# A change to a kernel

A Trainium2 kernel in raw Bass. Each change is traced through the code before it is run; then its result is given, and at the end why.

## The inputs

From the reference program:

~~~python
D_MODEL = 1024
BATCH = 1
SEQ = 256
DEPTH = 2
GMLP_GROUPS = 8
GMLP_GROUP_DIM = 64
GMLP_WIDTH = GMLP_GROUPS * GMLP_GROUP_DIM
CHUNK = 128
MLA_HEADS = 8
QK_NOPE_DIM = 64
QK_ROPE_DIM = 32
V_HEAD_DIM = 64
Q_LORA_RANK = 384
KV_LORA_RANK = 256
QK_HEAD_DIM = QK_NOPE_DIM + QK_ROPE_DIM
MLA_WIDTH = MLA_HEADS * V_HEAD_DIM
ROPE_THETA = 10000.0
Q_BLOCK = 128
IN_SPLITS = (
    GMLP_WIDTH,
    2 * GMLP_WIDTH,
    2 * GMLP_WIDTH + Q_LORA_RANK,
    2 * GMLP_WIDTH + Q_LORA_RANK + KV_LORA_RANK,
    2 * GMLP_WIDTH + Q_LORA_RANK + KV_LORA_RANK + QK_ROPE_DIM,
    2 * GMLP_WIDTH + Q_LORA_RANK + KV_LORA_RANK + QK_ROPE_DIM + D_MODEL,
)
IN_TOTAL = 2 * GMLP_WIDTH + Q_LORA_RANK + KV_LORA_RANK + QK_ROPE_DIM + 2 * D_MODEL
DENSE_FF = 2752
N_EXPERTS = 8
TOP_K = 2
EXPERT_FF = 3584
MOE_BLOCK = 128
N_DENSE = (DEPTH + 1) // 2
N_MOE = DEPTH // 2
EPS = 1e-6
kernel_name = "hybrid_gmlp_mla_moe_block"
_drawn_inputs = setup_inputs
def setup_inputs(seed: int = 0) -> dict:
    key = jax.random.key(seed)
    ks = iter(jax.random.split(key, 32))
    L, D = DEPTH, D_MODEL
    def nrm(shape, scale):
        return jax.random.normal(next(ks), shape, jnp.float32) * scale
    return {
        "x": nrm((BATCH, SEQ, D), 1.0),
        "c": nrm((BATCH, D), 1.0),
        "positions": jnp.broadcast_to(jnp.arange(SEQ, dtype=jnp.int32)[None, :], (BATCH, SEQ)),
        "ada_w": nrm((L, D, 6 * D), D ** -0.5),
        "ada_b": nrm((L, 6 * D), 0.02),
        "norm_mix_pre": 1.0 + nrm((L, D), 0.05),
        "norm_mix_post": 1.0 + nrm((L, D), 0.05),
        "norm_ffn_pre": 1.0 + nrm((L, D), 0.05),
        "norm_ffn_post": 1.0 + nrm((L, D), 0.05),
        "w_in": nrm((L, D, IN_TOTAL), D ** -0.5),
        "gmlp_ln_g": 1.0 + nrm((L, GMLP_WIDTH), 0.05),
        "gmlp_ln_b": nrm((L, GMLP_WIDTH), 0.02),
        "gmlp_ws": nrm((L, GMLP_GROUPS, CHUNK, CHUNK), CHUNK ** -0.5),
        "gmlp_bs": 1.0 + nrm((L, GMLP_GROUPS, CHUNK), 0.02),
        "mla_q_norm": 1.0 + nrm((L, Q_LORA_RANK), 0.05),
        "mla_w_uq": nrm((L, Q_LORA_RANK, MLA_HEADS * QK_HEAD_DIM), Q_LORA_RANK ** -0.5),
        "mla_kv_norm": 1.0 + nrm((L, KV_LORA_RANK), 0.05),
        "mla_w_ukv": nrm((L, KV_LORA_RANK, MLA_HEADS * (QK_NOPE_DIM + V_HEAD_DIM)), KV_LORA_RANK ** -0.5),
        "w_branch_a": nrm((L, GMLP_WIDTH, D), GMLP_WIDTH ** -0.5),
        "w_branch_b": nrm((L, MLA_WIDTH, D), MLA_WIDTH ** -0.5),
        "w_out": nrm((L, D, D), D ** -0.5),
        "ffn_w_gate": nrm((N_DENSE, D, DENSE_FF), D ** -0.5),
        "ffn_w_up": nrm((N_DENSE, D, DENSE_FF), D ** -0.5),
        "ffn_w_down": nrm((N_DENSE, DENSE_FF, D), DENSE_FF ** -0.5),
        "moe_router": nrm((N_MOE, D, N_EXPERTS), D ** -0.5),
        "moe_router_bias": nrm((N_MOE, N_EXPERTS), 0.01),
        "moe_w1": nrm((N_MOE, N_EXPERTS, D, EXPERT_FF), D ** -0.5),
        "moe_w3": nrm((N_MOE, N_EXPERTS, D, EXPERT_FF), D ** -0.5),
        "moe_w2": nrm((N_MOE, N_EXPERTS, EXPERT_FF, D), EXPERT_FF ** -0.5),
    }
def setup_inputs(seed=0):
    import zlib
    import numpy as np
    out = dict(_drawn_inputs(seed))
    spreads = {}
    factors = {'mla_q_norm': 5.888, 'gmlp_ln_b': 2.67}
    for name, (base, spread) in spreads.items():
        noise = np.random.default_rng([zlib.crc32(name.encode()), seed]).standard_normal(out[name].shape)
        drawn = base * np.exp(spread * noise) if base else spread * noise
        out[name] = __import__('jax').numpy.asarray(drawn.astype(out[name].dtype))
    for name, factor in factors.items():
        out[name] = (out[name] * factor).astype(out[name].dtype)
    return out
~~~

## The kernel

This version passes the check below. Parts that the changes do not touch are left out, as marked.

~~~python
from contextlib import ExitStack
import numpy as np
import concourse.bass as bass
from concourse import mybir
P = 128
D = 1024
SEQ = 256
T = SEQ // P
K = D // P
L = 2
GROUPS, GDIM = 8, 64
GW = GROUPS * GDIM
HEADS, NOPE, ROPE, VD = 8, 64, 32, 64
# ... lines 14 to 17 left out
HALF = ROPE // 2
THETA = 10000.0
FF_DENSE = 2752
FT = (FF_DENSE + P - 1) // P
FG = FT // 2
LASTROW = (FT * P - FF_DENSE)
EXPERTS = 8
FF_EXP = 3584
GRP = 512
NG = FF_EXP // GRP
SPARE = 3
ITEMS = EXPERTS + SPARE
CH = 2048
NRAW, NSPLIT = 7, 3
PER_ITEM = 6 * NG
# ... lines 33 to 38 stand in the diff
ALU = mybir.AluOpType
ACT = mybir.ActivationFunctionType
AX = mybir.AxisListType.X
SH_M, SC_M, G_M, SH_F, SC_F, G_F = range(6)
COL_C = 0
# ... lines 44 to 68 left out
WEIGHTS = mixer_chunks(0) + ffn_chunks() + mixer_chunks(1)
CHUNK = {name: s for s, (name, _, _, _) in enumerate(WEIGHTS)}
NW = len(WEIGHTS)
# ... lines 72 to 95 left out
def spot(kind, g, half=1, first=False):
    if kind == "w2":
        c = 6 * (g + 1) + 4 + half
    else:
        c = 6 * g + (0 if kind == "w1" else 2) + half
    return c if first and c < 4 else c - 2
# ... lines 102 to 115 left out
def build(nc, A, out):
    with ExitStack() as ctx:
        def sb(name, shape, dt=f32):
            return ctx.enter_context(nc.sbuf_tensor(name, shape, dt))
        def sem(name):
            return ctx.enter_context(nc.semaphore(name))
        raw = sb("raw", [P, NRAW, CH])
        hi = sb("hi", [P, NSPLIT, CH], f32r)
        lo = sb("lo", [P, NSPLIT, CH], f32r)
        x = sb("x_tok", [P, T, D])
        r2 = sb("r2", [P, T * D])
        r3 = sb("r3", [P, T * D])
        r4 = sb("r4", [P, 4 * 512])
        r5 = sb("r5", [P, T * HEADS * VD])
        r6 = sb("r6", [P, 2 * HEADS * SEQ])
        r7 = sb("r7", [P, D])
        gate_m = sb("gate_m", [P, D])
        acc = sb("ada_acc", [P, D])
        hTh, hTl = (sb(n, [P, K, SEQ], f32r) for n in ("hT_hi", "hT_lo"))
        bTh, bTl = (sb(n, [P, K, SEQ], f32r) for n in ("bT_hi", "bT_lo"))
        cols = sb("cols", [P, COLS])
        cact = sb("silu_c", [P, K])
        AB = sb("scale_shift", [P, 2 * L, 2, K])
        ident = sb("ident", [P, P])
        ones = sb("ones", [P, P])
        before = sb("before", [P, P])
        mask = sb("mask", [P, 2 * P])
        slots = sb("slots", [P, P])
        pos_i, posf = sb("pos_i", [P, T], i32), sb("posf", [P, T])
        inv = sb("inv_freq", [P, HALF])
        cosT, sinT = (sb(n, [P, T, HALF]) for n in ("cos", "sin"))
        ms, rstd = sb("mean_sq", [P, 4]), sb("rstd", [P, 4])
        bn, mv = sb("bn", [P, T, 6]), sb("mean_var", [P, T, 2])
        small = sb("small", [P, 4])
        warm = sb("warm", [P, 1])
        mx, nmx = sb("mx", [P, 6, 4]), sb("neg_max", [P, 6, 4])
        psum_p, rinv = sb("sum_p", [P, 6, 4]), sb("rinv", [P, T, HEADS])
        rope_t = sb("rope_t", [P, 2, T * HALF])
        lt_mask = sb("lt_mask", [P, EXPERTS, EXPERTS])
        spare_no = sb("spare_no", [P, SPARE, EXPERTS])
# ... lines 156 to 162 stand in the diff
        v_g = r2[:, 0:T * GW].rearrange("p (t d) -> p t d", t=T)
        u_g = r2[:, T * GW:2 * T * GW].rearrange("p (t d) -> p t d", t=T)
        scratch = r3[:, 0:T * D].rearrange("p (t d) -> p t d", t=T)
        hf = r3[:, 0:K * SEQ].rearrange("p (k s) -> p k s", k=K)
        NQ = T * (HEADS + 1) * QKD
        qk = r3[:, 0:NQ].rearrange("p (t h d) -> p t h d", t=T, h=HEADS + 1)
        k_tok = r4[:, 0:T * HEADS * QKD].rearrange("p (t h d) -> p t h d", t=T, h=HEADS)
        pT = r3[:, 0:4 * 512].rearrange("p (u s) -> p u s", u=4)
        lat = r4[:, 0:T * LATC * P].rearrange("p (t d) -> p t d", t=T)
        S = r4[:, :].rearrange("p (u s) -> p u s", u=4)
        v_tok = r5[:, :].rearrange("p (t d) -> p t d", t=T)
        qT = r6[0:QKD, 0:HEADS * SEQ].rearrange("p (h s) -> p h s", h=HEADS)
        kT = r6[0:QKD, HEADS * SEQ:2 * HEADS * SEQ].rearrange("p (h s) -> p h s", h=HEADS)
        ln_g, ln_b = r6[:, HEADS * SEQ:HEADS * SEQ + GW], r6[:, HEADS * SEQ + GW:HEADS * SEQ + 2 * GW]
# ... lines 177 to 186 stand in the diff
        def col(at, n=1):
            return cols[:, at:at + n]
        consts_in, small_in = sem("consts_in"), sem("small_in")
        x_in = sem("x_in")
        raw_full = [sem(f"raw_full{i}") for i in range(NRAW)]
        hi_done = sem("hi_done")
        raw_done = sem("raw_done")
        used = sem("used")
        ws_in, ln_in, post_m_in, post_f_in = (sem(n) for n in ("ws_in", "ln_in", "post_m_in", "post_f_in"))
        pool_setup, ws_masked = sem("pool_setup"), sem("ws_masked")
        cact_ready = sem("cact_ready")
        ada_acc, ada_full, ada_used = sem("ada_acc"), sem("ada_full"), sem("ada_used")
        ang_ready, rope_ready = sem("ang_ready"), sem("rope_ready")
        var_ready, rstd_ready = sem("var_ready"), sem("rstd_ready")
        sq_done, diag_ready, xt_full = (sem(n) for n in ("sq_done", "diag_ready", "xt_full"))
        hf_ready, hth_ready, ht_ready = sem("hf_ready"), sem("hth_ready"), sem("ht_ready")
        lat_copied, vu_done, lat_ready, latT_full = (sem(n) for n in ("lat_copied", "vu_done", "lat_ready", "latT_full"))
        latTh_ready, latT_ready = sem("latTh_ready"), sem("latT_ready")
        attn_copied, qk_ready = sem("attn_copied"), sem("qk_ready")
        qT_full, kT_full, qT_copied, kT_copied = (sem(n) for n in ("qT_full", "kT_full", "qT_copied", "kT_copied"))
        vn_ready, z_full, uz_ready = sem("vn_ready"), sem("z_full"), sem("uz_ready")
        sc_full, s_ready, nmx_ready, p_ready = (sem(n) for n in ("sc_full", "s_ready", "nmx_ready", "p_ready"))
        pT_full, pT_copied, o_full, o_ready = (sem(n) for n in ("pT_full", "pT_copied", "o_full", "o_ready"))
        brT_full, brTh_ready, brT_ready = sem("brT_full"), sem("brTh_ready"), sem("brT_ready")
        sig_done, mg_done, mth_ready, mt_ready = (sem(n) for n in ("sig_done", "mg_done", "mth_ready", "mt_ready"))
        y_full, x_done, sum_ready = sem("y_full"), sem("x_done"), sem("sum_ready")
        silu_done, hb_done, hbh_ready, hb_ready = (sem(n) for n in ("silu_done", "hb_done", "hbh_ready", "hb_ready"))
        router_full, ex_in, ex_done, sel_ready, count_full, pos_ready, gates_ready, route_ready = (
            sem(n) for n in ("router_full", "ex_in", "ex_done", "sel_ready", "count_full", "pos_ready", "gates_ready",
                             "route_ready"))
# ... lines 217 to 224 stand in the diff
        def _(sp):
            sp.dma_start(cols[:, :], A["cols"]).then_inc(consts_in, 16)
            for r, (kind, n, q) in enumerate(STREAM):
                if r >= NRAW:
                    sp.wait_ge(raw_done, r - NRAW + 1)
                if kind == "ada":
# ... lines 231 to 238 left out
            def item_loads(i, chunks, expert):
                for c, kind, g, half, before_ in chunks:
                    sp.wait_ge(raw_done, i * PER_ITEM + (NR + c - NRAW + 1))
                    e = expert - 1 if before_ else expert
                    src = A["moe_" + kind]
                    src = src[e, g, half] if isinstance(e, int) else \
                        src[bass.ds(e, 1), g, half, :, :].rearrange("e p n -> p (e n)")
# ... lines 246 to 252 left out
            spare = sp.value_load(info[0:1, ITEMS:ITEMS + 1], min_val=0, max_val=SPARE)
            with sp.If(spare > 0):
                with sp.Fori(EXPERTS, ITEMS) as i:
                    with sp.If(i < spare + EXPERTS):
                        expert = sp.value_load(info[0:1, bass.ds(i, 1)], min_val=0, max_val=EXPERTS - 1)
# ... lines 258 to 263 left out
        def _(pool):
# ... lines 265 to 271 left out
            def load_post(dst, name, l, s):
                pool.dma_start(dst[:, :], A[name][l:l + 1].to_broadcast([P, D])).then_inc(s, 16)
            def mask_ws(l):
                pool.wait_ge(ws_in, 16 * (l + 1))
                pool.affine_select(out=ws, in_=ws, compare_op=ALU.is_ge, fill=0.0, base=0,
                                   pattern=[[0, GROUPS], [1, P]], channel_multiplier=-1).then_inc(ws_masked, 1)
            pool.memset(warm[:, :], 1.0).then_inc(p_step, 1)
            pool.memset(ident[:, :], 0.0).then_inc(p_step, 1)
            pool.memset(ones[:, :], 1.0).then_inc(p_step, 1)
            pool.memset(before[:, :], 1.0).then_inc(p_step, 1)
            pool.memset(mask[:, :], 0.0).then_inc(p_step, 1)
            pool.memset(lt_mask[:, :, :], 1.0).then_inc(p_step, 1)
            for j in range(SPARE):
                pool.memset(spare_no[:, j, :], float(j)).then_inc(p_step, 1)
            for f in range(HALF):
                value = float(np.float32(1.0) / np.float32(THETA) ** np.float32(2.0 * f / ROPE))
# ... lines 288 to 294 stand in the diff
                               pattern=[[1, P]], channel_multiplier=-1).then_inc(pool_setup, 1)
            pool.affine_select(out=mask[:, P:2 * P], in_=mask[:, P:2 * P], compare_op=ALU.is_ge, fill=NEG, base=0,
                               pattern=[[-1, P]], channel_multiplier=1).then_inc(pool_setup, 1)
            pool.affine_select(out=lt_mask[:, :, :], in_=lt_mask[:, :, :], compare_op=ALU.is_gt, fill=0.0, base=0,
                               pattern=[[1, EXPERTS], [-1, EXPERTS]], channel_multiplier=0).then_inc(pool_setup, 1)
            pool.tensor_copy(slots[:, :], slots_i).then_inc(pool_setup, 1)
            pool.tensor_copy(eidx[:, :], eidx_i).then_inc(pool_setup, 1)
            def link(ins):
# ... lines 303 to 315 stand in the diff
                m = pool.tensor_scalar(ang[:, t, :], inv[:, :], posf[:, t:t + 1], None, ALU.mult)
            link(m)
            for dst, quarter in ((cosT, 0.25), (sinT, 0.0)):
                r, turn = (rope_t[:, z, 0:T * HALF].rearrange("p (t d) -> p t d", t=T) for z in range(2))
                link(pool.tensor_scalar(dst[:, :, :], ang[:, :, :], 1.0 / TWO_PI, quarter, ALU.mult, ALU.add))
                link(pool.tensor_scalar(dst[:, :, :], dst[:, :, :], BIG, None, ALU.add))
                link(pool.tensor_scalar(dst[:, :, :], dst[:, :, :], -BIG, None, ALU.add))
                for c, src in ((C1, ang[:, :, :]), (C2, r), (C3, r)):
                    link(pool.tensor_scalar(turn, dst[:, :, :], -c, None, ALU.mult))
                    link(pool.tensor_tensor(r, src, turn, ALU.add))
                link(pool.tensor_scalar(r, r, quarter * TWO_PI, LIMIT, ALU.add, ALU.min))
# ... lines 327 to 339 left out
            pool.wait_ge(x_done, 2 * T)
            load_ws(1)
            load_ln(1)
            mask_ws(1)
# ... lines 344 to 350 stand in the diff
            def hi_part(s):
                r = RAW_OF["w", s, 0]
                e = WEIGHTS[s][3]
                act.wait_ge(raw_full[r % NRAW], 16 * (r // NRAW + 1))
                if s >= NSPLIT:
                    act.wait_ge(used, s - NSPLIT + 1)
                act.activation(hi[:, s % NSPLIT, 0:e], raw[:, r % NRAW, 0:e], ACT.Copy).then_inc(hi_done, 1)
            def upto(name, ahead=2):
                while done[0] < min(CHUNK[name] + ahead + 1, NW):
                    hi_part(done[0])
                    done[0] += 1
            def need(name):
                act.wait_ge(used, CHUNK[name] + 1)
            def item_hi(i, lo_c, hi_c):
                for c in range(lo_c, hi_c):
                    slot, s = (NR + c) % NRAW, (NW + c) % NSPLIT
                    act.wait_ge(raw_full[slot], i * (16 * PER_ITEM // NRAW) + 16 * ((NR + c) // NRAW + 1))
                    act.wait_ge(used, i * PER_ITEM + (NW + c - NSPLIT + 1))
                    act.activation(hi[:, s, :], raw[:, slot, :], ACT.Copy).then_inc(hi_done, 1)
            roots, xs = [0], [0]
            def root(n, at=0):
                roots[0] += 1
                act.wait_ge(var_ready, roots[0])
                act.activation(rstd[:, at:at + n], ms[:, at:at + n], ACT.Sqrt).then_inc(rstd_ready, 1)
            def square(src, t, at):
                act.activation(scratch[:, t, :].rearrange("p (c s) -> p c s", c=2), src, ACT.Square, scale=D ** -0.5,
# ... lines 377 to 398 left out
            act.wait_ge(p_step, 1)
# ... lines 400 to 405 left out
            def mixer(l):
# ... lines 407 to 424 left out
                for kk in range(LATC):
                    act.wait_ge(latT_full, 3 * l + kk // 2 + 1)
                    at = COL_QN + l * QC + kk if kk < QC else COL_KVN + l * KC + kk - QC
                    act.activation(bTh[:, kk, :], ps[:, [5, 6, 0][kk // 2], (kk % 2) * SEQ:(kk % 2 + 1) * SEQ],
                                   ACT.Identity, scale=col(at)).then_inc(latTh_ready, 1)
# ... lines 430 to 493 left out
            def ffn():
                h_hi(1)
                for j in range(FG):
                    upto(f"fu{j}")
                    need(f"fu{j}")
                    for i in (2 * j, 2 * j + 1):
                        if i >= 4:
                            act.wait_ge(hb_ready, i - 3)
                        act.activation(r4[:, (i % 4) * SEQ:(i % 4 + 1) * SEQ], ps[:, i % 3, 0:SEQ], ACT.Silu).then_inc(silu_done, 1)
                    for i in (2 * j, 2 * j + 1):
                        act.wait_ge(hb_done, i + 1)
                        if i >= K:
                            act.wait_ge(used, CHUNK[f"fd{(i - K) // 2}"] + 1)
                        act.activation(bTh[:, i % K, :], r4[:, (i % 4) * SEQ:(i % 4 + 1) * SEQ], ACT.Copy).then_inc(hbh_ready, 1)
# ... lines 508 to 518 left out
            act.activation(r4[:, 1024:1024 + T * EXPERTS], r4[:, 1024:1024 + T * EXPERTS], ACT.Exp).then_inc(ex_done, 1)
            def gather_hi(i, par, h):
                act.wait_ge(m_xf, i * 2 + h + 1)
                act.activation(hTh[:, 4 * h:4 * h + 4, par * P:(par + 1) * P],
                               r3[:, 512 * h:512 * h + 512].rearrange("p (k s) -> p k s", k=4), ACT.Copy).then_inc(m_xh, 1)
            def hidden_hi(i, g):
                act.wait_ge(m_t, i * NG + g + 1)
                act.activation(bTh[:, 0:4, 0:P], ps[:, 6, :].rearrange("p (c s) -> p c s", c=4), ACT.Copy).then_inc(m_hh, 1)
# ... lines 527 to 532 stand in the diff
                        gather_hi(i, par, h)
                    if not ahead:
                        item_hi(i, 0, 2)
                at = [(3 if ahead else 2) if first else 0]
                def upto_c(c):
                    item_hi(i, at[0], c + 1)
                    at[0] = max(at[0], c + 1)
                for g in range(NG):
# ... lines 541 to 547 stand in the diff
                    if g:
# ... lines 549 to 556 stand in the diff
                        gather_hi(i + 1, 1 - par, g - (NG - 2))
# ... lines 558 to 563 stand in the diff
                item(j * 2 + 1, 1, False, True)
                item(j * 2 + 2, 0, False, True)
            item(EXPERTS - 1, 1, False, False)
            drain(EXPERTS - 1)
            act.wait_ge(route_ready, 1)
            spare = act.value_load(info[0:1, ITEMS:ITEMS + 1], min_val=0, max_val=SPARE)
# ... lines 570 to 576 left out
            for t in range(T):
                square(y_exp[:, t, :].rearrange("p (c s) -> p c s", c=2), t, t)
                root(1, t)
        @block.vector
        def _(dve):
            steps = [0]
            def link(ins):
                steps[0] += 1
                ins.then_inc(v_step, 1)
                dve.wait_ge(v_step, steps[0])
            done, sums, gates = [0], [0], [0]
            def acc_of(a):
                return r5 if a == 1 else acc
# ... lines 590 to 614 left out
            def ada_use(a, half):
# ... lines 616 to 619 left out
                if v in (G_M, G_F):
# ... lines 621 to 623 left out
                    dve.tensor_tensor(g, ps[:, 7, :], g, ALU.mult).then_inc(ada_used, 1)
# ... lines 625 to 628 left out
                dve.tensor_tensor(what, ps[:, 7, 0:K], bias, ALU.add).then_inc(ada_used, 1)
# ... lines 630 to 656 left out
            def item_lo(i, lo_c, hi_c):
                for c in range(lo_c, hi_c):
                    slot, s = (NR + c) % NRAW, (NW + c) % NSPLIT
                    dve.wait_ge(hi_done, i * PER_ITEM + (NW + c + 1))
# ... lines 661 to 668 left out
            def diagonal(t):
                dve.tensor_scalar(diag[:, t, :], ident[:, :], rstd[:, T + t:T + t + 1], None, ALU.mult).then_inc(diag_ready, 1)
# ... lines 671 to 703 left out
            def residual(n, t):
                dve.scalar_tensor_tensor(x[:, t, :], y_sb[:, t, :], rstd[:, t:t + 1], x[:, t, :], ALU.mult, ALU.add).then_inc(x_done, 1)
# ... lines 706 to 723 left out
            def mixer(l):
# ... lines 725 to 738 left out
                for kk in range(LATC):
                    dve.wait_ge(latTh_ready, LATC * l + min(kk - kk % 2 + 2, LATC))
                    at = COL_QN + l * QC + kk if kk < QC else COL_KVN + l * KC + kk - QC
                    dve.scalar_tensor_tensor(bTl[:, kk, :], ps[:, [5, 6, 0][kk // 2], (kk % 2) * SEQ:(kk % 2 + 1) * SEQ],
                                             col(at), bTh[:, kk, :].bitcast(f32), ALU.mult, ALU.subtract).then_inc(latT_ready, 1)
# ... lines 744 to 792 left out
                for u in range(6):
# ... lines 794 to 799 left out
                    dve.tensor_tensor(sv, ps[:, [2, 3, 4, 5, 6, 0][u], :].rearrange("p (h s) -> p h s", h=heads), mb, ALU.add).then_inc(s_ready, 1)
                    dve.wait_ge(s_ready, 6 * l + u + 1)
                    link(dve.reduce_max(mx[:, u, 0:heads], sv, AX))
                    dve.tensor_scalar(nmx[:, u, 0:heads], mx[:, u, 0:heads], -(QKD ** -0.5), None, ALU.mult).then_inc(nmx_ready, 1)
                upto(f"m{l}.ukv")
                for t in range(T):
# ... lines 806 to 812 left out
                    dve.tensor_tensor(o_tok[:, t, :].rearrange("p (h d) -> p h d", h=HEADS), ps[:, 2 + t, :].rearrange("p (h d) -> p h d", h=HEADS),
                                      rinv[:, t, :].unsqueeze(2).to_broadcast([P, HEADS, VD]), ALU.mult).then_inc(o_ready, 1)
# ... lines 815 to 824 left out
                for j in range(4):
# ... lines 826 to 828 left out
                    dve.wait_ge(used, CHUNK[f"m{l}.ab{j}"] + 1)
                    for m_ in range(2):
# ... lines 831 to 834 left out
                        dve.tensor_tensor(merged[:, mm, :], sg[:, 0:SEQ], sg[:, SEQ:2 * SEQ], ALU.add).then_inc(mg_done, 1)
# ... lines 836 to 840 left out
            def ffn():
                h_part(1)
                for j in range(FG):
                    upto(f"fu{j}")
                    for i in (2 * j, 2 * j + 1):
                        a = r4[:, (i % 4) * SEQ:(i % 4 + 1) * SEQ]
                        dve.wait_ge(silu_done, i + 1)
                        dve.tensor_tensor(a, a, ps[:, i % 3, SEQ:2 * SEQ], ALU.mult).then_inc(hb_done, 1)
# ... lines 849 to 894 left out
            dve.tensor_scalar(slot, slot, -1.0, None, ALU.add).then_inc(pos_ready, 1)
            dve.wait_ge(pos_ready, 1)
            def gates():
                dve.wait_ge(ex_done, 1)
                link(dve.tensor_tensor(ex, ex, sel, ALU.mult))
                link(dve.reduce_sum(small[:, T:2 * T], ex, AX))
                link(dve.reciprocal(small[:, T:2 * T], small[:, T:2 * T]))
                for t in range(T):
                    m = dve.tensor_scalar(gate_tab[:, t, 0:E], ex[:, t, :], small[:, T + t:T + t + 1], None, ALU.mult)
                m.then_inc(gates_ready, 1)
                dve.wait_ge(gates_ready, 1)
            def spares():
# ... lines 907 to 910 left out
                link(dve.tensor_tensor(ee, lt_mask[:, :, :], ov.unsqueeze(1).to_broadcast([P, E, E]), ALU.mult))
                link(dve.reduce_sum(orank, ee, AX))
                link(dve.tensor_tensor(one, spare_no[:, :, :], orank.unsqueeze(1).to_broadcast([P, SPARE, E]), ALU.is_equal))
                link(dve.tensor_tensor(one, one, ov.unsqueeze(1).to_broadcast([P, SPARE, E]), ALU.mult))
                link(dve.tensor_tensor(which, one, eidx[:, :].unsqueeze(1).to_broadcast([P, SPARE, E]), ALU.mult))
                dve.reduce_sum(info_f[:, E:ITEMS], which, AX)
                for t in range(T):
                    m = dve.scalar_tensor_tensor(w3[:, t], pos_tab[:, t, 0:E].unsqueeze(1).to_broadcast([P, SPARE, E]), 1.0 - P,
                                                 one, ALU.add, ALU.mult)
                link(m)
                link(dve.reduce_sum(pos_tab[:, :, E:ITEMS], w3, AX))
                link(dve.tensor_scalar(pos_tab[:, :, E:ITEMS], pos_tab[:, :, E:ITEMS], -1.0, None, ALU.add))
                for t in range(T):
                    m = dve.tensor_tensor(w3[:, t], gate_tab[:, t, 0:E].unsqueeze(1).to_broadcast([P, SPARE, E]), one, ALU.mult)
                link(m)
                link(dve.reduce_sum(gate_tab[:, :, E:ITEMS], w3, AX))
# ... lines 927 to 955 stand in the diff
                for kk in range(4):
                    k = 4 * h + kk
                    m = dve.tensor_scalar(r3[:, k * P:(k + 1) * P], ps[:, bank, kk * P:(kk + 1) * P],
                                          AB[:, 3, 0, k:k + 1], AB[:, 3, 1, k:k + 1], ALU.mult, ALU.add)
                m.then_inc(m_xf, 1)
            def gathered_lo(i, par, h):
                dve.wait_ge(m_xh, i * 2 + h + 1)
                at = slice(par * P, (par + 1) * P)
                dve.tensor_tensor(hTl[:, 4 * h:4 * h + 4, at], r3[:, 512 * h:512 * h + 512].rearrange("p (k s) -> p k s", k=4),
                                  hTh[:, 4 * h:4 * h + 4, at].bitcast(f32), ALU.subtract).then_inc(m_x, 1)
            def hidden(i, g, first):
                a = hs[g]
                dve.wait_ge(m_silu, i * NG + g + 1)
                dve.wait_ge(used, i * PER_ITEM + (NW + spot("w3", g, 1, first) + 1))
                dve.tensor_tensor(a, a, ps[:, 2 + g % 2, :], ALU.mult).then_inc(m_hb, 1)
            def hidden_lo(i, g):
                dve.wait_ge(m_hh, i * NG + g + 1)
                dve.tensor_tensor(bTl[:, 0:4, 0:P], ps[:, 6, :].rearrange("p (c s) -> p c s", c=4),
# ... lines 974 to 982 stand in the diff
                    if ahead:
# ... lines 984 to 995 stand in the diff
                at = [(3 if ahead else 2) if first else 0]
                def upto_c(c):
                    item_lo(i, at[0], c + 1)
                    at[0] = max(at[0], c + 1)
                for g in range(NG):
                    upto_c(spot("w1", g, 1, first) + 2)
                    if g:
# ... lines 1003 to 1019 stand in the diff
            def drain(i):
# ... lines 1021 to 1027 stand in the diff
                item(j * 2 + 1, 1, False, True)
                item(j * 2 + 2, 0, False, True)
            item(EXPERTS - 1, 1, False, False)
            drain(EXPERTS - 1)
            spare = dve.value_load(info[0:1, ITEMS:ITEMS + 1], min_val=0, max_val=SPARE)
# ... lines 1033 to 1038 left out
            post(3, [y_exp[:, t, :].rearrange("p (c s) -> p c s", c=2) for t in range(T)], gate_f, False)
        @block.tensor
        def _(pe):
            summed, gates = [0], [0]
            def three(o, wh, wl, mh, ml, first, last):
                pe.matmul(o, wh, mh, start=first, stop=False)
                pe.matmul(o, wh, ml, start=False, stop=False)
                return pe.matmul(o, wl, mh, start=False, stop=last)
            def ada_sum(a, half):
# ... lines 1048 to 1056 left out
                if v in (G_M, G_F):
                    m = pe.matmul(ps[:, 7, :], ones[:, :], acc[:, half * 512:(half + 1) * 512], start=True, stop=True)
# ... lines 1059 to 1067 left out
            def finish(name, m):
                m.then_inc(used, 1)
# ... lines 1070 to 1231 left out
            def ffn():
                h_turn(1)
                def down(j):
                    wh, wl = chunk(f"fd{j}")
                    pe.wait_ge(hb_ready, 2 * j + 2)
                    for t in range(T):
                        for half in range(2):
                            for i in (2 * j, 2 * j + 1):
                                rows = slice(LASTROW if i == FT - 1 else 0, P)
# ... lines 1241 to 1277 left out
            sel = r4[:, 1024 + T * EXPERTS:1024 + 2 * T * EXPERTS].rearrange("p (t e) -> p t e", t=T)
# ... lines 1279 to 1285 left out
            m.then_inc(count_full, 1)
            def gather(i, part, bank=7):
                for kk in range(4):
                    k = 4 * part + kk
                    for t in range(T):
# ... lines 1291 to 1296 stand in the diff
                    return hi[:, (NW + c) % NSPLIT, :], lo[:, (NW + c) % NSPLIT, :]
                def up(kind, g):
                    for half in range(2):
                        if kind == "w1" and g == 0:
                            pe.wait_ge(m_x, i * 2 + half + 1)
                        wh, wl = part(spot(kind, g, half, first))
                        for kk in range(4):
                            k = 4 * half + kk
                            w = slice(kk * GRP, (kk + 1) * GRP)
                            at = slice(par * P, (par + 1) * P)
                            m = three(ps[:, (0 if kind == "w1" else 2) + g % 2, :], hTh[:, k, at], hTl[:, k, at],
                                      wh[:, w], wl[:, w], k == 0, k == K - 1)
# ... lines 1309 to 1315 stand in the diff
                    gather(i, 0)
                    gather(i, 1, 6)
                else:
                    pe.wait_ge(m_silu, i * NG)
                for g in range(NG):
                    up("w1", g)
                    if g:
                        turn(i, g - 1)
                    elif not first:
# ... lines 1325 to 1357 stand in the diff
                    m = pe.transpose(ps[:, 6, c * P:(c + 1) * P], hs[g][:, c * P:(c + 1) * P], ident[:, :])
                m.then_inc(m_t, 1)
            def down(i, g, c0):
                pe.wait_ge(m_h, i * NG + g + 1)
                for half in range(2):
                    n = c0 + half
                    pe.wait_ge(raw_done, i * PER_ITEM + (NR + n + 1))
                    wh, wl = hi[:, (NW + n) % NSPLIT, :], lo[:, (NW + n) % NSPLIT, :]
                    for cc in range(2):
                        c = 2 * half + cc
                        for q in range(2):
                            w = slice(cc * D + q * 512, cc * D + (q + 1) * 512)
                            m = three(ps[:, 4 + q, :], bTh[:, c, 0:P], bTl[:, c, 0:P], wh[:, w], wl[:, w],
                                      g == 0 and c == 0, g == NG - 1 and c == 3)
# ... lines 1372 to 1378 stand in the diff
            def drain(i):
# ... lines 1380 to 1386 stand in the diff
            with pe.Fori(0, EXPERTS // 2 - 1) as j:
                item(j * 2 + 1, 1, False, True)
                item(j * 2 + 2, 0, False, True)
            item(EXPERTS - 1, 1, False, False)
            drain(EXPERTS - 1)
            spare = pe.value_load(info[0:1, ITEMS:ITEMS + 1], min_val=0, max_val=SPARE)
# ... lines 1393 to 1397 left out
OUT_SHAPE = (1, SEQ, D)
# ... lines 1399 to 1408 left out
def lay_out(i):
    w_in = i["w_in"]
    u, v, cq, kr, ga, gb = np.split(w_in, np.cumsum([GW, GW, QR, KVR + ROPE, D]), axis=-1)
# ... lines 1412 to 1417 left out
    w_ada = i["ada_w"].reshape(L, 4, 2, P, 6, D).transpose(0, 4, 1, 3, 2, 5).reshape(L, 6, 4, P, CH)
# ... lines 1419 to 1451 left out
~~~

## The check

Each version is built for the chip and then run in the instruction-level simulator with its race detector on. The run must end, and the outputs must be finite and agree with the reference within bounds. A version can fail by a data race, a semaphore race, a deadlock, NaN or inf, wrong values, a read of memory that it has not written, or a refusal by the build. The simulator fills memory that was never written with NaN and refuses most reads of bytes that still belong to an earlier tile.

## Change 1, to the kernel above

~~~diff
--- before.py
+++ after.py
@@ -33,6 +33,7 @@
 EPS = 1e-6
 NEG = -1.0e30
 LAG_SUM, LAG_USE = 3, 6
+SETUP = 10 + SPARE + HALF
 f32 = mybir.dt.float32
 f32r = mybir.dt.float32r
 i32 = mybir.dt.int32
@@ -156,7 +157,14 @@
         rb = sb("router_bias", [P, EXPERTS])
         eidx = sb("expert_idx", [P, EXPERTS])
         pos_tab, gate_tab = (sb(n, [P, T, ITEMS]) for n in ("pos_tab", "gate_tab"))
-        pg = sb("pg", [P, 2, T])
+        pg = sb("pg", [P, T])
+        vals = sb("slot_vals", [P, T, 4])
+        held = sb("slot_held", [P, 2, 4])
+        dump, ndump = sb("dump_row", [P, 1]), sb("neg_dump_row", [P, 1])
+        gidx, sidx = sb("gather_row", [P, 1], i32), sb("scatter_row", [P, 2], i32)
+        srow = sb("scatter_row_f", [P, 1])
+        rows_x = nc.dram_tensor("rows_x", [SEQ, D], f32, kind="Internal").ap()
+        rows_y = nc.dram_tensor("rows_y", [SEQ + P, D], f32, kind="Internal").ap()
         info = sb("info", [P, ITEMS + 1], i32)
         ps = ctx.enter_context(nc.psum_tensor("ps", [P, 8, 512], f32))
         y_sb = r2[:, :].rearrange("p (t d) -> p t d", t=T)
@@ -177,10 +185,13 @@
         o_tok = r6[:, 0:T * GW].rearrange("p (t d) -> p t d", t=T)
         merged = r6[:, HEADS * SEQ:2 * HEADS * SEQ].rearrange("p (k s) -> p k s", k=K)
         y_exp = r6[:, 0:T * D].rearrange("p (t d) -> p t d", t=T)
+        xn = r6[:, T * D:2 * T * D].rearrange("p (t d) -> p t d", t=T)
+        x_rows = acc
         ws = r7[:, :].rearrange("p (g t) -> p g t", g=GROUPS)
         gate_f = r7
         diag = r4[:, 4 * 512 - T * P:].rearrange("p (t s) -> p t s", t=T)
         slots_i, eidx_i = r4[:, 0:P].bitcast(i32), r4[:, P:P + EXPERTS].bitcast(i32)
+        tok_i = r4[:, P + EXPERTS:P + EXPERTS + T].bitcast(i32)
         ang = r4[:, 2 * P:2 * P + T * HALF].rearrange("p (t d) -> p t d", t=T)
         hs = [(r2 if g == NG - 1 else r3)[:, at:at + GRP] for g in range(NG)
               for at in [0 if g == NG - 1 else 1024 + GRP * (g % 2)]]
@@ -217,8 +228,11 @@
         m_pos, m_gath, m_xf, m_xh, m_x = (sem(n) for n in ("m_pos", "m_gath", "m_xf", "m_xh", "m_x"))
         m_gt, m_gtc, m_silu, m_hb, m_t, m_hh, m_h = (sem(n) for n in ("m_gt", "m_gtc", "m_silu", "m_hb", "m_t", "m_hh", "m_h"))
         m_yc, m_sc, m_acc = sem("m_yc"), sem("m_sc"), sem("m_acc")
+        xn_ready, xn_out, y_zero = sem("xn_ready"), sem("xn_out"), sem("y_zero")
+        first_hot, idx_full, idx_ready = sem("first_hot"), sem("idx_full"), sem("idx_ready")
+        rows_in, rows_out, y_in = sem("rows_in"), sem("rows_out"), sem("y_in")
         out_done = sem("out_done")
-        v_step, v_loop = sem("v_step"), sem("v_loop")
+        v_step, v_loop, v_rows = sem("v_step"), sem("v_loop"), sem("v_rows")
         p_step = sem("p_step")
         block = ctx.enter_context(nc.Block())
         @block.sync
@@ -288,7 +302,9 @@
                 pool.memset(inv[:, f:f + 1], value).then_inc(p_step, 1)
             pool.iota(slots_i, pattern=[[1, P]], base=0, channel_multiplier=0).then_inc(p_step, 1)
             pool.iota(eidx_i, pattern=[[1, EXPERTS]], base=0, channel_multiplier=0).then_inc(p_step, 1)
-            pool.wait_ge(p_step, 8 + SPARE + HALF)
+            pool.iota(tok_i, pattern=[[P, T]], base=0, channel_multiplier=1).then_inc(p_step, 1)
+            pool.memset(vals[:, :, :], 1.0).then_inc(p_step, 1)
+            pool.wait_ge(p_step, SETUP)
             pool.affine_select(out=ident[:, :], in_=ident[:, :], compare_op=ALU.not_equal, fill=1.0, base=0,
                                pattern=[[-1, P]], channel_multiplier=1).then_inc(pool_setup, 1)
             pool.affine_select(out=before[:, :], in_=before[:, :], compare_op=ALU.is_gt, fill=0.0, base=0,
@@ -303,13 +319,16 @@
                 steps[0] += 1
                 ins.then_inc(p_step, 1)
                 pool.wait_ge(p_step, steps[0])
-            steps = [8 + SPARE + HALF]
+            steps = [SETUP]
             TWO_PI = 2.0 * np.pi
             C1 = 6.28125
             C2 = float(np.round((TWO_PI - C1) * 2 ** 20) / 2 ** 20)
             C3 = float(TWO_PI - C1 - C2)
             BIG = 1.5 * 2.0 ** 23
             LIMIT = float(np.nextafter(np.float32(np.pi), np.float32(0)))
+            pool.tensor_copy(vals[:, :, 0], tok_i)
+            pool.tensor_scalar(dump[:, :], tok_i[:, 0:1], float(SEQ), None, ALU.add)
+            pool.tensor_scalar(ndump[:, :], tok_i[:, 0:1], -1.0, -float(SEQ), ALU.mult, ALU.add)
             pool.wait_ge(small_in, 32)
             link(pool.tensor_copy(posf[:, :], pos_i[:, :]))
             for t in range(T):
@@ -344,7 +363,26 @@
             pool.wait_ge(z_full, 2 * T)
             load_post(gate_f, "post_f", 1, post_f_in)
             pool.wait_ge(mt_ready, 2 * T)
-            pool.memset(r6[:, 0:T * D], 0.0).then_inc(m_acc, 1)
+            pool.memset(r6[:, 0:T * D], 0.0).then_inc(y_zero, 1)
+            pool.wait_ge(y_zero, 1)
+            pool.dma_start(rows_y[0:SEQ].rearrange("(t p) d -> p t d", p=P), y_exp).then_inc(y_in, 16)
+            pool.wait_ge(xn_ready, 1)
+            pool.dma_start(rows_x.rearrange("(t p) d -> p t d", p=P), xn).then_inc(xn_out, 16)
+            pool.wait_ge(xn_out, 16)
+            for i in range(EXPERTS):
+                if i + 1 < EXPERTS:
+                    pool.wait_ge(idx_ready, i + 2)
+                    pool.indirect_dma_start(out=x_rows[:, :], out_offset=None, in_=rows_x,
+                                            in_offset=bass.IndirectOffsetOnAxis(ap=gidx[:, 0:1], axis=0)).then_inc(rows_in, 16)
+                    if i == 0:
+                        pool.wait_ge(y_in, 16)
+                    else:
+                        pool.wait_ge(rows_out, 16 * i)
+                    pool.wait_ge(m_yc, i + 1)
+                    pool.indirect_dma_start(out=rows_y, out_offset=bass.IndirectOffsetOnAxis(ap=sidx[:, i % 2:i % 2 + 1], axis=0),
+                                            in_=r5[:, :], in_offset=None, compute_op=ALU.add).then_inc(rows_out, 16)
+            pool.wait_ge(rows_out, 16 * (EXPERTS - 1))
+            pool.dma_start(y_exp, rows_y[0:SEQ].rearrange("(t p) d -> p t d", p=P)).then_inc(y_in, 16)
         @block.scalar
         def _(act):
             done = [0]
@@ -527,6 +565,11 @@
             def copy_y(i, last):
                 act.wait_ge(used, i * PER_ITEM + (NW + last + 1))
                 act.activation(r5[:, :].rearrange("p (c s) -> p c s", c=2), ps[:, 4:6, :], ACT.Copy).then_inc(m_yc, 1)
+            def weighted_y(i, par, last):
+                act.wait_ge(used, i * PER_ITEM + (NW + last + 1))
+                act.wait_ge(rows_out, i * 16)
+                act.activation(r5[:, :].rearrange("p (c s) -> p c s", c=2), ps[:, 4:6, :], ACT.Identity,
+                               scale=held[:, par, 2:3]).then_inc(m_yc, 1)
             def item(i, par, first, ahead):
                 if first:
                     for h in range(2):
@@ -541,7 +584,7 @@
                     c = spot("w1", g, 1, first)
                     if g == 1 and not first:
                         upto_c(c + 1)
-                        copy_y(i - 1, spot("w2", NG - 1))
+                        weighted_y(i - 1, 1 - par, spot("w2", NG - 1))
                     upto_c(min(c + 2, PER_ITEM - 1))
                     act.wait_ge(used, i * PER_ITEM + (NW + c + 1))
                     act.activation(hs[g], ps[:, g % 2, :], ACT.Silu).then_inc(m_silu, 1)
@@ -549,8 +592,8 @@
                         hidden_hi(i, g - 1)
                     elif not first:
                         hidden_hi(i - 1, NG - 1)
-                    if g == 3:
-                        act.wait_ge(m_gt, i + 1)
+                    if g == 3 and not ahead:
+                        act.wait_ge(m_gt, i - (EXPERTS - 2))
                         act.activation(r4[:, 512:512 + SEQ], ps[:, 7, 0:SEQ], ACT.Copy).then_inc(m_gtc, 1)
                     if ahead and g >= NG - 2:
                         upto_c(min(c + 3, PER_ITEM - 1))
@@ -558,6 +601,8 @@
                 upto_c(PER_ITEM - 1)
             def drain(i):
                 hidden_hi(i, NG - 1)
+                if isinstance(i, int):
+                    act.wait_ge(rows_out, 16 * i)
                 copy_y(i, PER_ITEM - 1)
             item(0, 0, True, True)
             with act.Fori(0, EXPERTS // 2 - 1) as j:
@@ -927,29 +972,34 @@
                 dve.tensor_copy(info[:, :], info_f).then_inc(route_ready, 1)
                 dve.wait_ge(route_ready, 1)
             def one_hot(t, value):
-                return dve.tensor_scalar(r4[:, t * P:(t + 1) * P], slots[:, :], pg[:, 0, t:t + 1], value, ALU.is_equal, ALU.mult)
+                return dve.tensor_scalar(r4[:, t * P:(t + 1) * P], slots[:, :], pg[:, t:t + 1], value, ALU.is_equal, ALU.mult)
             def gate_hot(t):
-                return dve.tensor_scalar(r4[:, 256 + t * P:256 + (t + 1) * P], slots[:, :], pg[:, 0, t:t + 1], pg[:, 1, t:t + 1],
+                return dve.tensor_scalar(r4[:, 256 + t * P:256 + (t + 1) * P], slots[:, :], pg[:, t:t + 1], vals[:, t, 2:3],
                                          ALU.is_equal, ALU.mult)
-            def select(i):
-                dve.tensor_copy(pg[:, 0, :], pos_tab[:, :, bass.ds(i, 1)].rearrange("p t o -> p (t o)"))
-                dve.tensor_copy(pg[:, 1, :], gate_tab[:, :, bass.ds(i, 1)].rearrange("p t o -> p (t o)")).then_inc(v_loop, 1)
+            def select(i, by_row):
+                dve.tensor_copy(pg[:, :], pos_tab[:, :, bass.ds(i, 1)].rearrange("p t o -> p (t o)"))
+                dve.tensor_copy(vals[:, :, 2], gate_tab[:, :, bass.ds(i, 1)].rearrange("p t o -> p (t o)")).then_inc(v_loop, 1)
                 dve.wait_ge(v_loop, i + 1)
                 for t in range(T):
-                    one_hot(t, rstd[:, T + t:T + t + 1])
+                    one_hot(t, 1.0 if by_row else rstd[:, T + t:T + t + 1])
                     m = gate_hot(t)
                 m.then_inc(m_pos, 1)
             def select_first():
-                link(dve.tensor_copy(pg[:, 0, :], pos_tab[:, :, 0]))
+                link(dve.tensor_copy(pg[:, :], pos_tab[:, :, 0]))
                 for t in range(T):
                     m = one_hot(t, rstd[:, T + t:T + t + 1])
                 m.then_inc(m_pos, 1)
                 gates()
-                dve.tensor_copy(pg[:, 1, :], gate_tab[:, :, 0]).then_inc(v_loop, 1)
+                dve.tensor_copy(vals[:, :, 2], gate_tab[:, :, 0]).then_inc(v_loop, 1)
                 dve.wait_ge(v_loop, 1)
-                for t in range(T):
-                    m = gate_hot(t)
-                m.then_inc(gates_ready, 1)
+            def rows(i, par):
+                dve.wait_ge(idx_full, i + 1)
+                dve.tensor_copy(gidx[:, :], ps[:, 7, 0:1])
+                dve.tensor_copy(held[:, par, :], ps[:, 7, 0:4]).then_inc(v_rows, 1)
+                dve.wait_ge(v_rows, 2 * i + 1)
+                dve.scalar_tensor_tensor(srow[:, :], held[:, par, 1:2], ndump[:, :], held[:, par, 0:1], ALU.mult, ALU.add).then_inc(v_rows, 1)
+                dve.wait_ge(v_rows, 2 * i + 2)
+                dve.tensor_scalar(sidx[:, par:par + 1], srow[:, :], dump[:, :], None, ALU.add).then_inc(idx_ready, 1)
             def gathered(i, h, first):
                 dve.wait_ge(m_gath, i * 2 + h + 1)
                 bank = 6 if first and h else 7
@@ -974,9 +1024,11 @@
                                   bTh[:, 0:4, 0:P].bitcast(f32), ALU.subtract).then_inc(m_h, 1)
             def add_y(i, q, bank=7):
                 ya = y_exp[:, q // 2, (q % 2) * 512:(q % 2 + 1) * 512]
-                if q == 0:
-                    dve.wait_ge(m_acc, i * 4 + 1)
-                dve.wait_ge(m_sc, i * 4 + q + 1)
+                if q == 0 and isinstance(i, int):
+                    dve.wait_ge(y_in, 32)
+                elif q == 0:
+                    dve.wait_ge(m_acc, (i - (EXPERTS - 1)) * 4)
+                dve.wait_ge(m_sc, (i - (EXPERTS - 1)) * 4 + q + 1)
                 dve.tensor_tensor(ya, ya, ps[:, bank, :], ALU.add).then_inc(m_acc, 1)
             def item(i, par, first, ahead):
                 if first:
@@ -984,12 +1036,18 @@
                         select_first()
                         item_lo(0, 2, 3)
                     else:
-                        dve.wait_ge(m_gt, i)
-                        select(i)
+                        dve.wait_ge(m_gt, i - (EXPERTS - 1))
+                        select(i, False)
                     for h in range(2):
                         gathered(i, h, True)
                         gathered_lo(i, par, h)
                     if ahead:
+                        for t in range(T):
+                            m = one_hot(t, 1.0)
+                        m.then_inc(first_hot, 1)
+                        for t in range(T):
+                            m = dve.tensor_scalar(xn[:, t, :], x[:, t, :], rstd[:, T + t:T + t + 1], None, ALU.mult)
+                        m.then_inc(xn_ready, 1)
                         spares()
                     else:
                         item_lo(i, 0, 2)
@@ -1003,17 +1061,16 @@
                         hidden_lo(i, g - 1)
                     elif not first:
                         hidden_lo(i - 1, NG - 1)
-                    if not first and g in (1, 2):
-                        add_y(i - 1, 2 * g - 2)
-                    if ahead and g == 4:
-                        dve.wait_ge(m_gt, i + 1)
-                        select(i + 1)
+                    if ahead and g == 2:
+                        select(i + 1, True)
                     if ahead and g >= NG - 2:
                         gathered(i + 1, g - (NG - 2), False)
                     upto_c(spot("w3", g, 1, first) + 2)
                     hidden(i, g, first)
-                    if not first and g in (1, 2):
-                        add_y(i - 1, 2 * g - 1)
+                    if first and ahead and g == 1:
+                        rows(i, par)
+                    if ahead and g == 3:
+                        rows(i + 1, 1 - par)
                     if ahead and g >= NG - 2:
                         gathered_lo(i + 1, 1 - par, g - (NG - 2))
                 upto_c(PER_ITEM - 1)
@@ -1021,7 +1078,7 @@
                 hidden_lo(i, NG - 1)
                 for q in range(4):
                     add_y(i, q, DRAIN[q])
-                dve.wait_ge(m_acc, i * 4 + 5)
+                dve.wait_ge(m_acc, (i - (EXPERTS - 1)) * 4 + 4)
                 dve.memset(small[:, 0:1], 0.0)
             item(0, 0, True, True)
             with dve.Fori(0, EXPERTS // 2 - 1) as j:
@@ -1291,6 +1348,15 @@
                         m = pe.matmul(ps[:, bank, kk * P:(kk + 1) * P], x[:, t, k * P:(k + 1) * P], r4[:, t * P:(t + 1) * P],
                                       start=(t == 0), stop=(t == T - 1))
                 m.then_inc(m_gath, 1)
+            def slot_rows():
+                for t in range(T):
+                    m = pe.matmul(ps[:, 7, 0:4], r4[:, t * P:(t + 1) * P], vals[:, t, :], start=(t == 0), stop=(t == T - 1))
+                m.then_inc(idx_full, 1)
+            def turn_rows(part):
+                for kk in range(4):
+                    k = 4 * part + kk
+                    m = pe.transpose(ps[:, 7, kk * P:(kk + 1) * P], x_rows[:, k * P:(k + 1) * P], ident[:, :])
+                m.then_inc(m_gath, 1)
             def item(i, par, first, ahead):
                 def part(c):
                     pe.wait_ge(raw_done, i * PER_ITEM + (NR + c + 1))
@@ -1309,7 +1375,8 @@
                         m.then_inc(used, 1)
                 if first:
                     pe.wait_ge(m_pos, i + 1)
-                    pe.wait_ge(m_acc, i * 4 + 1)
+                    if not ahead:
+                        pe.wait_ge(m_acc, (i - (EXPERTS - 1)) * 4)
                     if ahead:
                         pe.wait_ge(pos_ready, 1)
                         pe.wait_ge(ht_ready, 16)
@@ -1325,33 +1392,30 @@
                         turn(i - 1, NG - 1)
                     if g == 1 and not first:
                         pe.wait_ge(m_yc, i)
-                        scatter(i - 1, 0)
-                    if g == 3:
-                        pe.wait_ge(m_acc, i * 4 + 1)
-                        if first and ahead:
-                            pe.wait_ge(m_xf, i * 2 + 1)
-                            pe.wait_ge(gates_ready, 2)
+                    if first and ahead and g == 1:
+                        pe.wait_ge(first_hot, 1)
+                        slot_rows()
+                    if ahead and g == 3:
+                        pe.wait_ge(m_pos, i + 2)
+                        pe.wait_ge(idx_ready, i + 1)
+                        slot_rows()
+                    if not ahead and g == 3:
                         for t in range(T):
                             m = pe.transpose(ps[:, 7, t * P:(t + 1) * P], r4[:, 256 + t * P:256 + (t + 1) * P], ident[:, :])
                         m.then_inc(m_gt, 1)
                     if ahead and g == NG - 2:
-                        pe.wait_ge(m_gtc, i + 1)
-                        pe.wait_ge(m_pos, i + 2)
-                        gather(i + 1, 0)
+                        pe.wait_ge(rows_in, i * 16 + 16)
+                        turn_rows(0)
                     if ahead and g == NG - 1:
                         pe.wait_ge(m_xf, i * 2 + 3)
-                        gather(i + 1, 1)
+                        turn_rows(1)
                     if first and ahead and g == 0:
                         pe.wait_ge(route_ready, 1)
                     up("w3", g)
-                    if g in (1, 2) and not first:
-                        scatter(i - 1, 2 * g - 1)
                     if g:
                         down(i, g - 1, spot("w2", g - 1, 0))
                     elif not first:
                         down(i - 1, NG - 1, spot("w2", NG - 1, 0))
-                    if g == 1 and not first:
-                        scatter(i - 1, 2)
             def turn(i, g):
                 pe.wait_ge(m_hb, i * NG + g + 1)
                 for c in range(4):
@@ -1372,7 +1436,7 @@
                     m.then_inc(used, 1)
             def scatter(i, q, bank=7):
                 if q and bank == 7:
-                    pe.wait_ge(m_acc, i * 4 + 1 + q)
+                    pe.wait_ge(m_acc, (i - (EXPERTS - 1)) * 4 + q)
                 m = pe.matmul(ps[:, bank, :], r4[:, 512 + (q // 2) * P:512 + (q // 2 + 1) * P], r5[:, (q % 2) * 512:(q % 2 + 1) * 512],
                               start=True, stop=True)
                 m.then_inc(m_sc, 1)
@@ -1380,7 +1444,7 @@
                 turn(i, NG - 1)
                 down(i, NG - 1, PER_ITEM - 2)
                 pe.wait_ge(m_yc, i + 1)
-                pe.wait_ge(m_gtc, i + 1)
+                pe.wait_ge(m_gtc, i - (EXPERTS - 2))
                 for q in range(4):
                     scatter(i, q, DRAIN[q])
             item(0, 0, True, True)
~~~

### Trace

1. Hunks in order.
- `SETUP`: a constant, 10 + 3 + 16 = 29.
- Tensors: `pg` becomes [P, T]; `vals`, `held`, `dump`, `ndump`, `gidx`, `sidx` [P, 2], `srow` are new; DRAM gains `rows_x` [256, D] and `rows_y` [384, D].
- Views: `xn` = r6[2048:4096], `x_rows` = acc, `tok_i` = r4[136:138].
- New semaphores: `xn_ready`, `xn_out`, `y_zero`, `first_hot`, `idx_full`, `idx_ready`, `rows_in`, `rows_out`, `y_in`, `v_rows`.
- Pool: one more iota and memset, constants, then a zero store, an `xn` store, and a loop of gathers and accumulating scatters.
- Act: `weighted_y` replaces the loop's `copy_y`; `m_gt` is renumbered.
- DVE: `select` moves to g == 2; `rows` is new; the loop's `add_y` goes away.
- PE: `slot_rows` and `turn_rows` on bank 7 replace the next-item gather; the loop's scatter matmuls go away.

2. Does the setup count hold? Six memsets, 3 for `spare_no`, 16 for `inv`, three iotas and `vals` give 29. `steps = [SETUP]` continues from it. `tok_i` is t·128 + p and ends at 138, below `ang` at 256. The uncounted writes of `vals`, `dump` and `ndump` precede counted Pool instructions, and the Trainium skill (PSUM page) calls the GpSimd queue strict FIFO. The partitions match, so no cross-core read occurs either.

3. Row arithmetic. `slot_rows` multiplies the one-hot by `vals`, giving (token, 1, gate, 1) for a filled slot and zeros for an empty one. `srow` = held1·ndump + held0, then plus `dump`: a filled slot gives the token, an empty one gives 256 + p. Destinations are unique within a scatter. An empty slot gathers row 0 and has gate 0, so its contribution is 0.

4. `rows_y` coverage. The store initialises `rows_y[0:SEQ]` only. Empty slots accumulate into rows 256..383, which no printed line writes. With 512 assignments over eight experts, empty slots are certain in some expert, so the accumulate reads unwritten DRAM there. The final load takes only rows 0..255, so the NaN stays out of the output. Whether the simulator objects to an accumulate on those rows is not settled by the printed lines; this remains an open risk.

5. Deadlock. Item 0: DVE gives `first_hot`, `xn_ready`; PE does `slot_rows` at g = 1; DVE does `rows(0)`, idx_ready = 1; `select(1)` at g = 2 gives m_pos = 2; PE at g = 3 needs m_pos 2 and idx_ready 1; `rows(1)` gives 2. Pool then gathers row set 1, rows_in = 16, which PE needs at g = 5. Middle item 3: rows_in 64 needs the pool's iteration 3, which follows scatter 2, whose m_yc 3 comes at g = 1 of item 3. Last: item 7 has m_yc 7 for scatter 6, rows_out 112, and the drain waits 16·7 = 112. No cycle appears.

6. Buffers of the gather. `gidx` is rewritten by `rows(i + 2)` in item i + 1; the gather of i + 1 completed before rows_in, then m_gath, then DVE's `gathered` in item i. `x_rows` is refilled only after idx_ready i + 3, later than both `turn_rows` reads. The schedule that places the last earlier use of `acc` lies in omitted lines. The r5 rewrite in `weighted_y` waits rows_out i·16, closing it against scatter i − 1.

7. Bank 7. DVE's copies in `rows(i + 1)` precede idx_ready i + 2, hence the gather, hence rows_in and `turn_rows(0)`. The second turn waits `m_xf`. `slot_rows` of the next item waits a later DVE `m_pos`. That sequence closes. In item 0, `one_hot(t, 1.0)` overwrites r4 only after both `m_gath` waits, and `select(1)` only after `rows(0)` waited `idx_full`.

8. `held` and `sidx` are two-deep by parity. Is two enough for `held`? `weighted_y(i)` runs in item i + 1 at g = 1, before Act's Silu for g = 1; DVE's `hidden` waits that m_silu before `rows(i + 2)` at g = 3 overwrites the same column. Closed.

9. Is two enough for `sidx`? The reader is the pool's scatter i: `ap=sidx[:, i % 2:i % 2 + 1]`, issued after `pool.wait_ge(m_yc, i + 1)`, thus not before item i + 1, g = 1. The writer is `dve.tensor_scalar(sidx[:, par:par + 1], ...)` in `rows(i + 2)`, item i + 1, g = 3. For i = 0: scatter 0 reads `sidx[:, 0]`, needing m_yc 1 from item 1, g = 1. In item 1, par is 1, and `rows(2, 0)` writes `sidx[:, 0]`.

10. What could order them? DVE in `rows(2)` waits idx_full 3 and v_rows. PE's third `slot_rows` waits m_pos 3 and idx_ready 2. Act between g = 1 and g = 3 waits weights, `used` and hidden parts; its `weighted_y(0)` waited only rows_out 0. The next wait on scatter 0's 16 is `weighted_y(1)` in item 2. The pool's next product, rows_in 32, is awaited by PE at g = 5 and itself needs idx_ready 3, which follows the write. So nothing returns from the pool to DVE between m_yc 1 and the overwrite.

11. Does reading the offsets at issue help? The issue is also unordered with DVE, since nothing returns from the pool to DVE between m_yc and the overwrite. The DMA skill page says a completion semaphore is the ordering an author has; none is awaited here. The same pair recurs for i = 1 through 5, through item 6's `rows(7, 1)`.

12. Remaining places. The renumbered `m_acc`, `m_gt` and `m_gtc` start at 0 for item 7: m_gt 1, m_gtc 1, m_acc 4 after the drain, then 4 for spare item 8. `y_in` reaches 16 and then 32, the first completed before the second is issued. `y_exp` is added to only after 32.

13. Ranking. The unordered pair on `sidx` exists on every schedule and is a data race, whatever the usual timing. The unwritten dump rows are a second risk, reported as NaN or an unwritten read if the simulator inspects accumulate destinations. The forecast is a data race on the scatter indices.

Verdict before the run: it fails with a data race (chance of passing: 17 in 100).

### Result

The version failed with a data race.

~~~text
RaceCondition: Single-core race (core 0)
WRITE(scatter_row) without proper synchronization with prior op READ(scatter_row) that updates rows_out to 16, but this WRITE only waited on rows_out >= 0.
Prior Instruction I-1047 :  PL DMACopy out=[dt.float32@rows_y_set:[[1024, 384], [1, 1024]]] in=[dt.float32@r5_set:[[1024, 128], [1, 1024]], dt.int32@scatter_row_set:[[2, 128], [1, 1]], R[Pool_last_index_1045]] queue=qPoolDynamic mode=Copy oob_is_err=True cce_op=AluOpType.add single_packet=False ant_dge_precooked=False  update:S[rows_out]+=16
Current Instruction I-4613 : DVE TensorScalarPtr wait:S[v_rows]>=R[DVE_tmp_4610] out=[dt.int32@scatter_row_set:[[2, 128], [1, 1]]] in=[dt.float32@scatter_row_f_set:[[1, 128], [1, 1]], dt.float32@dump_row_set:[[1, 128], [1, 1]]] op0=AluOpType.add reverse0=False op1=AluOpType.bypass reverse1=False apply_transpose=False is_tensor_scalar_addr=False is_scalar_tensor_tensor=False is_tensor_tensor_scan=False negate_second_output=False  update:S[idx_ready]++1
~~~

## Trying a fix

Steps 9 and 10 found it. I-1047 is the Pool scatter reading `scatter_row` and raising `rows_out` to 16; I-4613 is the final `sidx` write in `rows`, ordered after `rows_out` >= 0 only. The repair must order `rows(i + 1, 1 - par)` after scatter i - 1, whose count is 16·i.

~~~diff
--- before.py
+++ after.py
@@ -1071,4 +1071,6 @@
                         rows(i, par)
                     if ahead and g == 3:
+                        if not first:
+                            dve.wait_ge(rows_out, i * 16)
                         rows(i + 1, 1 - par)
                     if ahead and g >= NG - 2:
~~~

In item i the wait covers scatter i - 1, the last reader of the column being replaced. That scatter needs `idx_ready` i + 1, from the preceding `rows`, and `m_yc` i, from g == 1, so no cycle is added. Pool's own `rows_out` waits serialise the increments, so no semaphore race follows. `gidx` is already ordered through `rows_in` and `m_gath`. The remaining risks are the unwritten dump rows of `rows_y` and a later fault that this one hid. Chance of passing: 82 in 100.

The patched version passed the check.

The run confirms that the `rows_out` wait removes the reported race and brings no deadlock or semaphore race; the patched version was not run on a chip. It cures the fault and keeps the whole change. It gives up DVE running past scatter i - 1 at `g == 3`. Only the `sidx` write needs that order, so the wait could stand just before it in `rows`, sparing the `gidx` and `held` copies.

## Why change 1 failed

A buffer of DMA offsets may be rewritten only after the writer knows that the DMA that last read it is complete, in this kernel by that DMA's completion count coming back to the writer. Here `idx_full` and the DVE's own count say nothing of Pool's scatter. Before the change the scatter was PE matmuls, followed in PE order by the transposes that raise `m_gt`, which both Act and DVE awaited before rewriting r4.

A chip could be harmed too: the code leaves the scatter's issue itself unordered with the overwrite, and the Trainium skill (DMA page) offers a completion semaphore as the ordering. A late scatter would add expert 0's results at expert 2's rows (not run).

The trace in hindsight. Steps 9 and 10 decided it: column 0, `rows(2)`, and no path back from Pool to DVE. Recounted, 29 setup steps, `m_yc` 1, `rows_in` 32, `rows_out` 112 and pairs i = 0 to 5 hold. One sentence of step 10 is false: `weighted_y(1)` is not the next wait on scatter 0's 16 in every engine, since Pool's `pool.wait_ge(rows_out, 16 * i)` at i = 1 waits for it too. That wait comes after `idx_ready` 3, so the step's conclusion stands. Step 4's doubt about unwritten rows 256 to 383 is settled for the simulator: the patched version still initialises only `rows_y[0:SEQ]`, and it passes. That says nothing of a chip. Step 6 left the last earlier use of `acc` to omitted lines.

To carry over. When an indirect DMA takes its offsets from a two-column buffer, check that the writer of each column waits on the completion count of the DMA that last read it; waits guarding the payload buffer may come one item too late.
